# A change to a kernel

A Trainium2 kernel in raw Bass. Each change is traced through the code before it is run; then its result is given, and at the end why.

## The inputs

From the reference program:

~~~python
D_MODEL = 1024
BATCH = 1
SEQ = 1024
DEPTH = 1
CHUNK = 64
NORM_EPS = 1e-6
MIX_WIDTH = D_MODEL
POOL_WIDTH = MIX_WIDTH // 2
POOL_WINDOWS = (2, 4, 8, 16)
POOL_GROUPS = len(POOL_WINDOWS)
POOL_GROUP_DIM = POOL_WIDTH // POOL_GROUPS
GDN_HEAD_DIM = 128
GDN_WIDTH = MIX_WIDTH - POOL_WIDTH
GDN_HEADS = GDN_WIDTH // GDN_HEAD_DIM
CONV_WIDTH = 4
SPLIT_POINTS = (POOL_WIDTH, POOL_WIDTH + GDN_WIDTH, POOL_WIDTH + 2 * GDN_WIDTH, POOL_WIDTH + 3 * GDN_WIDTH, POOL_WIDTH + 4 * GDN_WIDTH, POOL_WIDTH + 4 * GDN_WIDTH + GDN_HEADS)
IN_PROJ_COLS = POOL_WIDTH + 4 * GDN_WIDTH + 2 * GDN_HEADS
PEER_HEADS = 8
PEER_N_KEYS = 128
PEER_N_EXPERTS = PEER_N_KEYS * PEER_N_KEYS
PEER_QUERY_DIM = 256
PEER_HALF = PEER_QUERY_DIM // 2
PEER_TOPK = 16
PEER_TOKEN_BLOCK = 128
kernel_name = "hybrid_pool_gdn_peer_block"
~~~

The reference program's inputs, by name, type and shape:

~~~text
x: float32 [1, 1024, 1024]
norm_mix_gain: float32 [1, 1024]
w_in: float32 [1, 1024, 2568]
conv_w: float32 [1, 4, 1536]
a_log: float32 [1, 4]
dt_bias: float32 [1, 4]
gdn_out_gain: float32 [1, 128]
w_pool: float32 [1, 4, 128, 128]
b_pool: float32 [1, 4, 128]
pool_scale: float32 [1, 512]
w_out: float32 [1, 1024, 1024]
norm_ffn_gain: float32 [1, 1024]
peer_w_query: float32 [1, 1024, 2048]
peer_sub_keys_1: float32 [1, 8, 128, 128]
peer_sub_keys_2: float32 [1, 8, 128, 128]
peer_expert_u: float32 [1, 16384, 1024]
peer_expert_v: float32 [1, 16384, 1024]
norm_final_gain: float32 [1024]
~~~

## The kernel

This version passes the check below. Parts that the changes do not touch are left out, as marked.

~~~python
from contextlib import ExitStack, contextmanager
import numpy as np
import concourse.bass as bass
from concourse import mybir
P = 128
SEQ, DM = 1024, 1024
TILES = SEQ // P
DB = DM // P
CHUNK = 64
HALF = 512
HEADS = 4
HD = 128
# ... lines 13 to 16 left out
PHEADS, NKEYS, TOPK = 8, 128, 16
QD = 2 * P
PICKS = PHEADS * TOPK
# ... lines 20 to 37 left out
class Chain:
    def __init__(self, engine, sem):
        self.engine, self.sem, self.base, self.n = engine, sem, 0, 0
    def mark(self, instruction):
        self.n += 1
        instruction.then_inc(self.sem, 1)
    def settle(self):
        self.engine.wait_ge(self.sem, self.base + self.n)
    def link(self, instruction):
        self.mark(instruction)
        self.settle()
# ... lines 49 to 59 left out
        self.ap, self.at = ap, 0
# ... lines 61 to 64 left out
def constants():
# ... lines 66 to 70 left out
    cols = [j == i, np.broadcast_to(np.arange(TOPK), (P, TOPK)), (j % CHUNK) == i[:, :CHUNK], np.ones((P, P)), level, same & (j <= i), same & (j > i)]
# ... lines 72 to 77 left out
def build(nc, a, out):
    F32, I32, U32 = mybir.dt.float32, mybir.dt.int32, mybir.dt.uint32
    ALU, ACT, AX = mybir.AluOpType, mybir.ActivationFunctionType, mybir.AxisListType
    PE, V, A, G = nc.tensor, nc.vector, nc.scalar, nc.gpsimd
    ds = bass.ds
    top = ExitStack()
    def sb(name, cols, dtype=F32):
# ... lines 85 to 91 left out
    def over_cols(ap, cols=P):
        return ap.unsqueeze(2).to_broadcast([ap.shape[0], ap.shape[1], cols])
    with top:
        bank = [top.enter_context(nc.psum_tensor(f"bank{n}", [P, HALF], F32))[:, :] for n in range(8)]
        vc = Chain(V, sem("vector_chain"))
# ... lines 97 to 100 left out
        stat = sb("stat", 32)
        eps_col = sb("eps_col", 1)
# ... lines 103 to 126 left out
        causal, after = masks[:, 0:P], masks[:, P:2 * P]
# ... lines 128 to 144 left out
        x_first_in, x_second_in, eps_set, const_in, wz_in, small_in, gains_in = (
            sem(n) for n in ("x_first_in", "x_second_in", "eps_set", "const_in", "wz_in", "small_in", "gains_in"))
# ... lines 147 to 150 left out
        PAIRS = TILES // 2
        def z_banks(p):
            return bank[(2, 6)[p % 2]], bank[(3, 7)[p % 2]], bank[4 + p % 2]
        with nc.Block() as block:
            @block.sync
            def _(sp):
# ... lines 157 to 160 left out
                sp.dma_start(wz, a["wz"]).then_inc(wz_in, 16)
# ... lines 162 to 173 left out
            def _(act):
                def root_mean(n):
                    if n > 1:
                        act.wait_ge(x_in[n - 2], 16)
                    A.activation(junk, x_all[:, ORDER[n] * DM:(ORDER[n] + 1) * DM], ACT.Square, accum_out=stat[:, n:n + 1]).then_inc(sq_made, 1)
                    act.wait_ge(ms_made, n + 1)
                    A.activation(stat[:, n + 16:n + 17], stat[:, n + 8:n + 9], ACT.Sqrt).then_inc(root_made, 1)
                def keep(n):
                    act.wait_ge(turned, n + 1)
                    if n > 3:
                        act.wait_ge(z_made, (n - 4) // 2 + 1)
                        act.wait_ge(hn_kept, n - 3)
                    A.activation(hn_tile[n % 4][:, 0:HALF], bank[0], ACT.Copy)
                    A.activation(hn_tile[n % 4][:, HALF:DM], bank[1], ACT.Copy).then_inc(tile_kept, 1)
                def keep_z(p):
# ... lines 189 to 191 left out
                    A.activation(z_all[:, t * HALF:t * HALF + 2 * P], first[:, 0:2 * P], ACT.Copy)
                    A.activation(ab_all[:, t * 8:t * 8 + 4], first[:, 2 * P:ZW], ACT.Copy)
                    A.activation(ab_all[:, t * 8 + 4:t * 8 + 8], second[:, 0:4], ACT.Copy)
                    A.activation(z_all[:, t * HALF + 2 * P:(t + 1) * HALF], second[:, 4:ZW], ACT.Copy)
                    t = ORDER[2 * p + 1]
                    A.activation(ab_all[:, t * 8:t * 8 + 8], other[:, 0:8], ACT.Copy).then_inc(z_kept, 1)
                act.wait_ge(eps_set, 1)
                A.activation(stat[:, 31:32], eps_col, ACT.Sqrt)
                act.wait_ge(x_first_in, 16)
# ... lines 201 to 207 stand in the diff
                    if n > 2 and n % 2 == 1:
                        keep_z((n - 3) // 2)
                keep_z(PAIRS - 1)
            @block.vector
            def _(dve):
                def mean(n):
                    dve.wait_ge(sq_made, n + 1)
                    V.tensor_scalar(stat[:, n + 8:n + 9], stat[:, n:n + 1], 1.0 / DM, EPS, ALU.mult, ALU.add).then_inc(ms_made, 1)
                def scale(n):
                    dve.wait_ge(root_made, n + 1)
                    V.reciprocal(stat[:, n + 24:n + 25], stat[:, n + 16:n + 17]).then_inc(rstd_made, 1)
                def norm(n):
# ... lines 220 to 222 left out
                    V.scalar_tensor_tensor(hn, x_all[:, ORDER[n] * DM:(ORDER[n] + 1) * DM], stat[:, n + 24:n + 25],
                                           gain_mix, ALU.mult, ALU.mult).then_inc(hn_made, 1)
                V.memset(eps_col, EPS).then_inc(eps_set, 1)
                mean(0)
                scale(0)
# ... lines 228 to 230 left out
                scale(1)
                for n in range(1, TILES):
                    norm(n)
                    if n + 1 < TILES:
                        mean(n + 1)
                        scale(n + 1)
            @block.tensor
            def _(pe):
                def turn(n):
                    pe.wait_ge(hn_made, n + 1)
                    if n > 0:
                        pe.wait_ge(tile_kept, n)
# ... lines 243 to 272 stand in the diff
            def _(pool):
                for n in range(TILES):
                    pool.wait_ge(tile_kept, n + 1)
                    t = ORDER[n]
                    to = (hn_t if t < FRONT else hn_now).rearrange("p (d s) -> p d s", d=DB)[:, :, t % FRONT * P:(t % FRONT + 1) * P]
                    G.tensor_copy(to, hn_tile[n % 4].rearrange("p (d s) -> p d s", d=DB)).then_inc(hn_kept, 1)
# ... lines 279 to 287 left out
        front_tile = work[:, lasting.at + DM:lasting.at + DM + HALF]
# ... lines 289 to 308 left out
        with nc.Block() as block:
# ... lines 310 to 375 left out
            def _(act):
# ... lines 377 to 409 left out
                A.activation(dec_end, bank[6][:, TH:2 * TH], ACT.Exp).then_inc(exps_done, 1)
                silu(0)
                for u in range(2, SOON):
# ... lines 413 to 415 left out
                    if 2 <= u < 4:
                        part = z_all[:, (u - 2) * DM:(u - 1) * DM]
                        A.activation(part, part, ACT.Silu).then_inc(z_silu, 1)
# ... lines 419 to 421 left out
            def _(dve):
# ... lines 423 to 456 left out
                def pool_out(g):
# ... lines 458 to 460 left out
                    V.tensor_scalar(pool_t[:, g * FS + P:(g + 1) * FS], bank[4 + g % 2][:, P:],
                                    b_pool[:, g:g + 1], pool_scale[:, g:g + 1], ALU.add, ALU.mult).then_inc(pool_kept, 1)
# ... lines 463 to 471 left out
                V.scalar_tensor_tensor(by_tile(log_dec), by_tile(sp_c), -1.0, over_tiles(stat[:, 0:HEADS]), ALU.mult, ALU.mult).then_inc(dec_made, 1)
# ... lines 473 to 491 left out
        mixed_out, x_tile_in = sem("mixed_out"), sem("x_tile_in")
        cut = Cut(work[:, lasting.at:])
        h_now, hf_tile = cut(DM), [cut(DM), cut(DM)]
        hf_t = cut(DM)
# ... lines 496 to 499 left out
        gates, gate_sum, gate_scale = cut(PICKS), cut(PHEADS), cut(PHEADS)
        val, ix, ix_f = cut(2 * TOPK), cut(2 * TOPK).bitcast(U32), cut(2 * TOPK)
        found, pos_f = cut(2 * TOPK), val
        same = cut(2 * TOPK * TOPK)
        left, pairs = same[:, 0:2 * P], same[:, 2 * P:4 * P]
# ... lines 505 to 511 stand in the diff
            def __init__(self, take, banks, stats):
                self.dec, self.row, self.solve, self.scores, self.v_beta, self.k_beta = (take(W) for _ in range(6))
                self.kept = take(3 * W)
                self.keys, self.q_dec, self.inv_t = (self.kept[:, n * W:(n + 1) * W] for n in range(3))
                self.half = [b[:, n * W:(n + 1) * W] for b in banks for n in range(2)]
                self.sums, self.means, self.roots, self.rstds = (o_stat[stats][:, 2 * n:2 * n + 2] for n in range(4))
# ... lines 518 to 520 left out
        keys_late = work[:, lasting.at + cut.at:lasting.at + cut.at + 2 * (PHEADS - FRONT_HEADS) * NKEYS]
# ... lines 522 to 524 left out
        first_gain, first_gain_in = over_hn(DM), sem("first_gain_in")
# ... lines 526 to 532 left out
        def pair(ap):
            return ap.rearrange("p (h c) -> p h c", h=2)
        def over_pair(ap):
            return ap.unsqueeze(1).to_broadcast([P, 2, P])
        def raw(u, kind):
# ... lines 538 to 540 left out
            return pair((at.q_dec, at.inv_t, at.keys)[kind])
        names = ("rhs_made", "rows_made", "kqv_in", "turned_kv", "diff_made", "exps_made", "inv_t_made", "inv_turned",
                 "queries_made", "inv_made", "lower_made", "kv_scaled", "prod_made", "prod_kept", "corr_made", "inv_done",
                 "level_done", "uw_made", "uw_kept", "ws_made", "v_new_made", "gain_made", "state_made", "o_made", "o_kept", "mean_made",
                 "root_made", "z_in", "gated", "gated_turned", "mixed_made")
        D = {n: sem("d_" + n) for n in names}
        names = ("hf_made", "hf_turned", "hf_kept", "scored", "picked", "gates_made", "gates_scaled", "used", "dot_made", "gelu_made",
                 "weights_made", "diag_made", "f_sumsq", "f_mean", "f_root", "out_made", "out_stored",
                 "mixed_in", "h_made", "scores_read", "n_sumsq", "n_mean", "n_root", "crossed", "straight", "ffn_gain", "fin_gain", "h_used")
        X = {n: sem("x_" + n) for n in names}
        names = ("weights_in", "w_pool_in", "projected", "raw_kept", "summed", "silu_made", "square_made",
                 "second", "root_made", "done", "stored")
# ... lines 553 to 559 stand in the diff
        FIRST_SLOT = (13, 45)
        WEIGHTS = 17 - BEGUN
        HALVES = 4 * PHEADS
        PROJECT = (75, 77, 80, 82)
        RESIDUAL, NEXT_SUM, NEXT_MEAN, NEXT_ROOT, QUERY, TURN, TURNED = 84, 85, 86, 87, 88, 89, 91
        FFN_GAIN, FIN_GAIN = 86, 8
        SCORES = (TOPK - 4, TOPK - 3)
# ... lines 567 to 571 left out
        low, high = slice(0, CHUNK), slice(CHUNK, P)
# ... lines 573 to 598 left out
        def half_weight(n):
            j, s, part = n // 4, n // 2 % 2, n % 2
# ... lines 601 to 606 left out
        def mixed_bank(t, half):
            return bank[half] if t > 0 else bank[7 - 5 * half]
        with nc.Block() as block:
            @block.gpsimd
            def _(pool):
                pool.wait_ge(w_score_kept, FRONT_HALVES)
                pool.wait_ge(D["mixed_made"], 2)
                pool.wait_ge(pool_stored, 16 * 4)
                for t in range(TILES):
                    for j in range(PHEADS):
                        pool.wait_ge(X["picked"], t * PHEADS + (j + 1))
# ... lines 618 to 622 left out
            def _(sp):
                def load_x(t):
# ... lines 625 to 634 left out
                    sp.dma_start(h_now, a["x"][t * P:(t + 1) * P, :]).then_inc(x_tile_in, 16)
                def load_pool(t):
# ... lines 637 to 640 left out
                    sp.dma_start(hf_tile[t % 2][:, 0:HALF], pool_tiles[t, :, :]).then_inc(X["mixed_in"], 16)
                def store(t):
                    sp.wait_ge(X["out_made"], t + 1)
                    sp.dma_start(out[t * P:(t + 1) * P, :], hf_tile[t % 2]).then_inc(X["out_stored"], 16)
                def load_query(n):
                    sp.dma_start(w_query[n], a["w_query"][n, :, :]).then_inc(w_query_in[n], 16)
                def load_late_heads(blocks):
                    sp.dma_start(w_score.rearrange("p (d k) -> p d k", d=DB)[:, blocks, FRONT_HEADS * QD:],
                                 a["w_late"].rearrange("p (d k) -> p d k", d=DB)[:, blocks, :]).then_inc(w_late_in, 16)
# ... lines 650 to 654 left out
                def load_z(u):
# ... lines 656 to 658 left out
                    sp.dma_start(place(u).k_beta, z_tiles[u // 2, u % 2, :, :]).then_inc(D["z_in"], 16)
# ... lines 660 to 665 left out
                sp.dma_start(first_gain, a["gain_ffn"].partition_broadcast(P)).then_inc(first_gain_in, 16)
# ... lines 667 to 696 left out
                sp.dma_start(out[SEQ - P:, 0:HALF], hf_tile[(TILES - 1) % 2][:, 0:HALF]).then_inc(X["out_stored"], 16)
                sp.wait_ge(X["out_made"], TILES)
                sp.dma_start(out[SEQ - P:, HALF:], hf_tile[(TILES - 1) % 2][:, HALF:]).then_inc(X["out_stored"], 16)
                sp.wait_ge(X["out_stored"], 16 * (TILES + 1))
            @block.scalar
            def _(act):
                def delta(s, u):
                    at = place(u)
                    if s == 2:
                        act.wait_ge(D["diff_made"], u + 1)
                        A.activation(at.dec, at.dec, ACT.Exp)
                        A.activation(at.row, at.half[0], ACT.Exp).then_inc(D["exps_made"], 1)
                    elif s == 5:
                        act.wait_ge(D["inv_turned"], u + 1)
                        act.wait_ge(D["queries_made"], u + 1)
                        A.activation(at.row, at.half[0], ACT.Copy).then_inc(D["inv_made"], 1)
                    elif s in range(6, 6 + 3 * NL, 3):
                        act.wait_ge(D["prod_made"], nth(u, s // 3 - 2, NL))
                        A.activation(at.dec, at.half[1], ACT.Copy).then_inc(D["prod_kept"], 1)
                    elif s == 21:
                        act.wait_ge(D["uw_made"], u + 1)
                        A.activation(at.v_beta, at.half[4], ACT.Copy)
                        A.activation(at.k_beta, at.half[5], ACT.Copy).then_inc(D["uw_kept"], 1)
                    elif s == 28:
                        act.wait_ge(D["o_made"], u + 1)
                        A.activation(at.solve, at.half[2], ACT.Copy)
                        for h in range(2):
                            m = A.activation(at.dec[:, h * P:(h + 1) * P], at.half[2][:, h * P:(h + 1) * P], ACT.Square,
                                             accum_out=at.sums[:, h:h + 1])
                        m.then_inc(D["o_kept"], 1)
                    elif s == 31:
                        act.wait_ge(D["mean_made"], u + 1)
                        A.activation(at.roots, at.means, ACT.Sqrt).then_inc(D["root_made"], 1)
                    elif s == 34:
# ... lines 731 to 734 left out
                        A.activation(hf_tile[n % 2][:, HALF + u % 2 * W:HALF + (u % 2 + 1) * W], turn_place(u), ACT.Copy,
                                     scale=out_gain).then_inc(D["mixed_made"], 1)
                def keep_weights(n):
                    j, s, part, at = half_weight(n)
# ... lines 739 to 744 left out
                    to = w_score.rearrange("p (d k) -> p d k", d=DB)[:, 4 * part:4 * part + 4, j * QD + s * P:j * QD + (s + 1) * P]
                    A.activation(to, at.rearrange("p (d k) -> p d k", d=4), ACT.Copy).then_inc(w_score_kept, 1)
                def keep_pool(u, at):
# ... lines 748 to 750 left out
                    A.activation(old, at[:, FS - old.shape[1]:], ACT.Copy)
                    A.activation(raw_front[u % 2][:, PAD:], at, ACT.Copy).then_inc(raw_kept, 1)
                def turned(t):
                    act.wait_ge(X["hf_turned"], t + 1)
                    A.activation(hf_t[:, 0:HALF], bank[0], ACT.Copy)
                    A.activation(hf_t[:, HALF:DM], bank[1], ACT.Copy).then_inc(X["hf_kept"], 1)
# ... lines 757 to 763 stand in the diff
                        cols = slice(half * HALF, (half + 1) * HALF)
                        A.activation(hf_tile[t % 2][low, cols], low_sum[half][high], ACT.Copy)
                        A.activation(hf_tile[t % 2][high, cols], high_sum[half][low], ACT.Copy).then_inc(X["crossed"], 1)
                def final_sum(t):
                    act.wait_ge(X["straight"], t + 1)
                    act.wait_ge(X["h_used"], min(t + 2, TILES))
                    A.activation(h_now, hf_tile[t % 2], ACT.Square, accum_out=f_stat[:, 0:1]).then_inc(X["f_sumsq"], 1)
                def final_root(t):
                    act.wait_ge(X["f_mean"], t + 1)
                    A.activation(f_stat[:, 2:3], f_stat[:, 1:2], ACT.Sqrt).then_inc(X["f_root"], 1)
                def next_sum(t):
                    act.wait_ge(X["h_made"], t + 1)
                    A.activation(hf_tile[t % 2], h_now, ACT.Square, accum_out=n_stat[:, 0:1]).then_inc(X["n_sumsq"], 1)
                def next_root(t):
                    act.wait_ge(X["n_mean"], t + 1)
                    A.activation(n_stat[:, 2:3], n_stat[:, 1:2], ACT.Sqrt).then_inc(X["n_root"], 1)
                def load_unit(w):
                    tile, j = GROWN_AT[w] // PHEADS, GROWN_AT[w] % PHEADS
# ... lines 782 to 792 left out
                def finish_unit(m, k):
                    i = GROWTH[m]
                    if k == 2 and i < Z_UNIT:
                        act.wait_ge(U["summed"], sums(m + 1))
                        if i < 12:
# ... lines 798 to 800 left out
                            if i < 8:
                                act.wait_ge(U["silu_made"], silus(m + 1))
                                A.activation(raw_now[:, PAD:], unit_now[:, 0:PW], ACT.Square).then_inc(U["square_made"], 1)
                    if k == 5 and i < 8:
                        act.wait_ge(U["second"], seconds(m + 1))
                        A.activation(sum_now[:, PAD:], bank[2], ACT.Sqrt, bias=eps_col).then_inc(U["root_made"], 1)
# ... lines 807 to 817 left out
                def begin_unit(w, k):
# ... lines 819 to 821 left out
                    if k == 11:
# ... lines 823 to 831 left out
                        else:
# ... lines 833 to 837 left out
                            A.activation(raw_now[:, PAD:], bank[2], ACT.Copy).then_inc(U["raw_kept"], 1)
# ... lines 839 to 858 left out
                def gated_identity(q):
# ... lines 860 to 862 left out
                    if q < (TILES - 1) * PICKS:
                        act.wait_ge(X["used"], USED0 + q + 1 - DIAGS)
                        A.activation(diag[k % DIAGS], pair_ident, ACT.Copy, scale=gates[:, ds(j * TOPK + k, 1)]).then_inc(X["weights_made"], 1)
                    else:
                        act.wait_ge(X["used"], USED0 + max(q + 1 - DIAGS // 2, (TILES - 1) * PICKS - DIAGS + 2 * (q % 4) + 2))
                        A.activation(whole_diag[k % (DIAGS // 2)], ident, ACT.Copy, scale=gates[:, ds(j * TOPK + k, 1)]).then_inc(X["weights_made"], 1)
                def pick(t, j, k):
# ... lines 870 to 873 left out
                    act.wait_ge(X["weights_made"], n)
                    of = diag[k % DIAGS] if t < TILES - 1 else whole_diag[k % (DIAGS // 2)]
                    A.activation(of, of, ACT.Copy, scale=scored_gelu[:, k:k + 1]).then_inc(X["diag_made"], 1)
                    if n + 1 < TILES * PICKS:
                        gated_identity(n + 1)
# ... lines 879 to 900 stand in the diff
                gated_identity(0)
                gated_identity(1)
                for t in range(TILES):
                    last = t == TILES - 1
                    for q in range(PICKS):
                        j, k = q // TOPK, q % TOPK
                        pick(t, j, k)
                        unit(t * PHEADS + j, k)
                        for n in late_halves(t, q - 1):
                            keep_weights(n)
                        if k == 9 and not (last and j == PHEADS - 1):
                            gate(t * PHEADS + (j + 1), (j + 1) % PHEADS)
# ... lines 913 to 923 left out
                        if last and q == 104:
                            act.wait_ge(X["fin_gain"], TILES)
                            act.wait_ge(X["scored"], TILES * PHEADS)
                            A.activation(hf_t[:, 0:HALF], bank[0], ACT.Copy)
                            A.activation(hf_t[:, HALF:], bank[1], ACT.Copy).then_inc(last_gain, 1)
# ... lines 929 to 933 left out
                for half in range(2):
                    act.wait_ge(*((first_sum, 1) if half == 0 else (X["used"], USED0 + TILES * PICKS)))
                    cols = slice(half * HALF, (half + 1) * HALF)
# ... lines 937 to 940 left out
            def _(dve):
                def delta(s, u):
# ... lines 943 to 946 left out
                    if s == 0:
# ... lines 948 to 955 left out
                        V.tensor_tensor(pair(at.row), over_pair(ident), over_cols(beta[:, two]), ALU.mult).then_inc(D["rhs_made"], 1)
                    elif s == 1:
                        dve.wait_ge(D["rows_made"], u + 1)
                        vc.link(V.tensor_tensor(pair(at.dec), pair(at.half[0]), over_cols(log_sum[:, two]), ALU.subtract))
                        V.scalar_tensor_tensor(pair(at.dec), causal_only, 0.0, pair(at.dec), ALU.is_gt, ALU.mult).then_inc(D["diff_made"], 1)
                    elif s == 3:
# ... lines 962 to 969 left out
                        V.tensor_tensor(pair(at.inv_t), over_pair(ident), pair(at.inv_t), ALU.subtract).then_inc(D["inv_t_made"], 1)
                    elif s == 4:
                        V.tensor_copy(at.ends.rearrange("p (h c) -> p h c", h=2),
                                      at.row.rearrange("p (h c k) -> p h c k", h=2, c=2)[:, :, :, CHUNK - 1])
                        V.scalar_tensor_tensor(pair(at.q_dec), raw(u, 0), Q_SCALE, pair(at.row), ALU.mult, ALU.mult).then_inc(D["queries_made"], 1)
# ... lines 975 to 980 left out
                    elif s == 6:
                        V.tensor_tensor(pair(at.keys), pair(at.half[4]), over_cols(dec_end[:, two]), ALU.mult).then_inc(D["kv_scaled"], 1)
# ... lines 983 to 990 left out
                    elif s in (23, 27):
                        c = (s - 23) // 4
                        of = slice(c * CHUNK, (c + 1) * CHUNK)
# ... lines 994 to 996 left out
                    elif s in (25, 29):
# ... lines 998 to 1003 left out
                        for h in range(2):
                            cols = slice(h * P, (h + 1) * P)
                            m = V.scalar_tensor_tensor(new[:, cols], old[:, cols], at.ends[:, 2 * h + c:2 * h + c + 1],
                                                       at.half[1][:, cols], ALU.mult, ALU.add)
                        m.then_inc(D["state_made"], 1)
# ... lines 1009 to 1020 stand in the diff
                def pool_step(g, i):
                    u, window = 12 + g, POOL_WINDOWS[g]
                    if i == 0:
                        dve.wait_ge(raw_kept, u + 1)
                    else:
                        vc.settle()
                    if i <= g:
                        src, dst = raw_front[u % 2] if i == 0 else y[(i - 1) % 2], y[i % 2]
                        vc.mark(V.tensor_tensor(dst[:, PAD:], src[:, PAD:], src[:, PAD - (1 << i):PAD + FS - (1 << i)], ALU.add))
                    elif i == g + 1:
                        dve.wait_ge(pooled, g - 1)
                        vc.mark(V.scalar_tensor_tensor(diff[g % 2], y[g % 2][:, PAD:], 1.0 / window, raw_front[u % 2][:, PAD:], ALU.mult, ALU.subtract))
                    elif i == g + 2:
                        vc.mark(V.tensor_tensor(diff[g % 2][:, 0:PAD], y[g % 2][:, PAD:2 * PAD], inv_count[:, g * PAD:(g + 1) * PAD], ALU.mult))
# ... lines 1035 to 1037 left out
                def pool_out(g, at):
# ... lines 1039 to 1041 left out
                    V.tensor_scalar(pool_t[:, g * FS + P:(g + 1) * FS], at[:, P:],
                                    b_pool[:, g:g + 1], pool_scale[:, g:g + 1], ALU.add, ALU.mult).then_inc(pool_kept, 1)
                def residual(t):
# ... lines 1045 to 1049 left out
                    m.then_inc(X["h_made"], 1)
                def next_mean(t):
                    dve.wait_ge(X["n_sumsq"], t + 1)
                    V.tensor_scalar(n_stat[:, 1:2], n_stat[:, 0:1], 1.0 / DM, EPS, ALU.mult, ALU.add).then_inc(X["n_mean"], 1)
                def query(t):
                    dve.wait_ge(X["n_root"], t + 1)
                    vc.link(V.reciprocal(n_stat[:, 3:4], n_stat[:, 2:3]))
                    dve.wait_ge(X["ffn_gain"], t)
                    for half in range(2):
                        cols = slice(half * HALF, (half + 1) * HALF)
                        m = V.scalar_tensor_tensor(hf_tile[t % 2][:, cols], h_now[:, cols], n_stat[:, 3:4], bank[half], ALU.mult, ALU.mult)
                    m.then_inc(X["hf_made"], 1)
# ... lines 1062 to 1076 left out
                def search(k, n, jp):
                    three = same.rearrange("p (k i) -> p k i", i=TOPK)
                    if k < 8:
                        piece, part = k // 2 % 2, k // 4 * 2 + k % 2
                        of = slice(piece * TOPK, (piece + 1) * TOPK)
                        if k == 0:
                            dve.wait_ge(*((X["scored"], n + 1) if n > 0 else (B["scored_half"], 1)))
                        if k == 2:
                            vc.settle()
                            if n == 0:
                                dve.wait_ge(X["scored"], 1)
# ... lines 1088 to 1107 left out
                    elif k == 14:
                        vc.settle()
                        for h in range(2):
                            part = three[:, h * TOPK:(h + 1) * TOPK, :]
                            m = V.tensor_tensor(part, part, ix_f[:, h * TOPK:(h + 1) * TOPK].unsqueeze(1).to_broadcast([P, TOPK, TOPK]), ALU.mult)
                        vc.mark(m)
                    else:
                        vc.settle()
                        vc.link(V.tensor_reduce(found, three, AX.X, ALU.add))
                        V.scalar_tensor_tensor(picks[:, ds(jp * TOPK, TOPK)], found[:, 0:TOPK], float(NKEYS),
                                               found[:, TOPK:], ALU.mult, ALU.add).then_inc(X["picked"], 1)
                        dve.wait_ge(X["picked"], n + 1)
                def gate(n, j):
                    dve.wait_ge(X["gates_made"], n + 1)
                    vc.link(V.reciprocal(gate_scale[:, ds(j, 1)], gate_sum[:, ds(j, 1)]))
                    part = gates[:, ds(j * TOPK, TOPK)]
                    V.tensor_scalar(part, part, gate_scale[:, ds(j, 1)], None, ALU.mult).then_inc(X["gates_scaled"], 1)
                def take_sum(t):
                    h = hf_tile[t % 2]
                    for half in range(2):
                        cols = slice(half * HALF, (half + 1) * HALF)
# ... lines 1129 to 1132 left out
                def final_mean(t):
                    dve.wait_ge(X["f_sumsq"], t + 1)
                    V.tensor_scalar(f_stat[:, 1:2], f_stat[:, 0:1], 1.0 / DM, EPS, ALU.mult, ALU.add).then_inc(X["f_mean"], 1)
                def final_out(t):
# ... lines 1137 to 1142 left out
                    for half in range(2):
                        cols = slice(half * HALF, (half + 1) * HALF)
# ... lines 1145 to 1149 left out
                def unit(head, k):
# ... lines 1151 to 1158 left out
                    if is_pool(m) and k == 5:
# ... lines 1160 to 1162 left out
                        V.tensor_scalar(unit_now[:, 0:PW], bank[2], b_pool[:, g:g + 1], pool_scale[:, g:g + 1], ALU.add, ALU.mult).then_inc(U["done"], 1)
# ... lines 1164 to 1187 left out
                    if step == 0 and first_of_tile:
                        dve.wait_ge(X["h_used"], head // PHEADS + 1)
                        dve.wait_ge(X["f_sumsq"], head // PHEADS)
# ... lines 1191 to 1203 left out
                for s in range(STEPS):
# ... lines 1205 to 1210 left out
                        pool_step(2, n - 9)
                    if n == 16:
                        pool_out(2, bank[2])
                    if 17 <= n < 24:
                        pool_step(3, n - 17)
# ... lines 1216 to 1237 stand in the diff
                    for q in range(PICKS):
                        j, k = q // TOPK, q % TOPK
                        n = t * PHEADS + j
                        dve.wait_ge(got[k % RING], (n * TOPK + k) // RING * 16 + 16)
                        row = ring[k % RING][:, 0:DM]
                        V.tensor_tensor_reduce(out=row, in0=row, in1=hf_tile[t % 2], scale=1.0, scalar=0.0, op0=ALU.mult, op1=ALU.add,
                                               accum_out=dots[:, k:k + 1]).then_inc(X["dot_made"], 1)
                        if n + AHEAD < TILES * PHEADS:
                            search(k, n + AHEAD, (j + AHEAD) % PHEADS)
# ... lines 1247 to 1270 left out
            def _(pe):
# ... lines 1272 to 1276 left out
                def delta(s, u):
                    at = place(u)
                    mine = state[:, u % 2 * W:(u % 2 + 1) * W]
                    if s == 0:
                        pe.wait_ge(D["rhs_made"], u + 1)
                        if u == 2:
                            pe.wait_ge(w_score_kept, HALVES)
# ... lines 1284 to 1324 left out
                    elif s == 20:
# ... lines 1326 to 1328 left out
                        two(at.half[5], at.k_beta, at.inv_t).then_inc(D["uw_made"], 1)
                    elif s == 21:
# ... lines 1331 to 1333 left out
                        two(at.half[0], at.k_beta, mine).then_inc(D["ws_made"], 1)
                    elif s == 25:
                        pe.wait_ge(D["state_made"], nth(u, 0, 2))
                        two(at.half[0], at.k_beta, at.row).then_inc(D["ws_made"], 1)
                    elif s in (23, 27):
# ... lines 1339 to 1341 left out
                        for h in range(2):
                            cols = slice(h * P, (h + 1) * P)
                            m = PE.matmul(at.half[1][:, cols], at.keys[of, cols], at.dec[of, cols], start=True, stop=True)
                        m.then_inc(D["gain_made"], 1)
                        if c == 1:
                            for h in range(2):
                                cols = slice(h * P, (h + 1) * P)
# ... lines 1349 to 1358 left out
                def weight_product(n):
                    j, s, part, at = half_weight(n)
# ... lines 1361 to 1425 left out
                def turn(t):
                    pe.wait_ge(X["hf_made"], t + 1)
                    for d in range(DB):
                        m = PE.transpose(bank[d // 4][:, (d % 4) * P:(d % 4 + 1) * P], hf_tile[t % 2][:, d * P:(d + 1) * P], ident)
                    m.then_inc(X["hf_turned"], 1)
                def project(t, part):
# ... lines 1432 to 1435 left out
                    if part > 1:
                        pe.wait_ge(D["mixed_made"], 2 * t + part - 1)
                    blocks = ([(0, d) for d in range(4)], [(1, d) for d in range(4)],
# ... lines 1439 to 1453 left out
                def pool_product(g, at):
                    pe.wait_ge(sums_made, 12 + g + 1)
                    pe.wait_ge(raw_kept, 12 + g + 1)
                    if g == 3:
                        pe.wait_ge(w_score_kept, 4)
                    PE.matmul(at, w_pool[:, g * P:(g + 1) * P], diff[g % 2], start=True, stop=True).then_inc(pooled, 1)
                def first_pool(step):
                    if step == 0:
                        pe.wait_ge(w_out_in, 16)
                        pe.wait_ge(pool_kept, 4)
                        pe.wait_ge(w_score_kept, 4)
# ... lines 1465 to 1467 left out
                def head(n, j, blocks=range(DB)):
                    if blocks[0] == 0:
                        if n > 0:
                            pe.wait_ge(X["scores_read"], n)
                        if n < PHEADS:
                            pe.wait_ge(w_score_kept, 4 * n + 4)
# ... lines 1474 to 1481 left out
                    if blocks[-1] == DB - 1:
                        m.then_inc(X["scored"], 1)
# ... lines 1484 to 1498 left out
                        first_pool(s - FIRST_POOL)
                for half in range(2):
                    for d in range(4, DB):
                        if half == 0 and d % 2 == 0:
                            pe.wait_ge(D["mixed_made"], d // 2 - 1)
# ... lines 1504 to 1523 stand in the diff
                    head(n, n)
                for t in range(TILES):
                    last = t == TILES - 1
                    if t > 0:
                        pe.wait_ge(X["straight"], t)
                        pe.wait_ge(X["crossed"], 2 * t)
                    for q in range(PICKS):
# ... lines 1531 to 1534 left out
                        if last:
                            if q == 0:
                                pe.wait_ge(X["h_made"], t + 1)
                                for half in range(2):
                                    m = PE.matmul(low_sum[half], ident, h_now[:, half * HALF:(half + 1) * HALF], start=True, stop=False)
# ... lines 1540 to 1547 left out
                        elif q == 1:
                            pe.wait_ge(X["h_made"], t + 1)
                            for half in range(2):
                                cols = slice(half * HALF, (half + 1) * HALF)
# ... lines 1552 to 1580 left out
                        if k in SCORES and n < TILES * PHEADS:
                            part = SCORES.index(k)
                            if part == 0 and j + 1 + AHEAD == PHEADS:
                                pe.wait_ge(X["hf_kept"], t + 2)
# ... lines 1585 to 1632 left out
~~~

## The check

Each version is built for the chip and then run in the instruction-level simulator with its race detector on. The run must end, and the outputs must be finite and agree with the reference within bounds. A version can fail by a data race, a semaphore race, a deadlock, NaN or inf, wrong values, a read of memory that it has not written, or a refusal by the build. The simulator fills memory that was never written with NaN and refuses most reads of bytes that still belong to an earlier tile.

## Change 1, to the kernel above

~~~diff
--- before.py
+++ after.py
@@ -201,7 +201,11 @@
                 root_mean(0)
                 act.wait_ge(x_second_in, 16)
                 root_mean(1)
-                for n in range(TILES):
+                keep(0)
+                keep(1)
+                root_mean(2)
+                root_mean(3)
+                for n in range(2, TILES):
                     keep(n)
                     if n + 2 < TILES:
                         root_mean(n + 2)
@@ -243,30 +247,35 @@
                     for d in range(DB):
                         m = PE.transpose(bank[d // 4][:, (d % 4) * P:(d % 4 + 1) * P], hn[:, d * P:(d + 1) * P], ident)
                     m.then_inc(turned, 1)
-                def project_z(p, half):
-                    if half == 0:
+                def project_z(p, blocks):
+                    if blocks[0] == 0:
                         pe.wait_ge(tile_kept, 2 * p + 2)
                         if p > 1:
                             pe.wait_ge(z_kept, p - 1)
                     first, second, other = z_banks(p)
-                    for d in range(half * 4, half * 4 + 4):
+                    for d in blocks:
                         at = hn_tile[2 * p % 4][:, d * P:(d + 1) * P]
                         w = wz[:, 2 * d * ZW:2 * (d + 1) * ZW]
                         PE.matmul(first[:, 0:ZW], at, w[:, 0:ZW], start=(d == 0), stop=(d == DB - 1))
                         PE.matmul(second[:, 0:ZW], at, w[:, ZW:], start=(d == 0), stop=(d == DB - 1))
                         m = PE.matmul(other[:, 0:8], hn_tile[(2 * p + 1) % 4][:, d * P:(d + 1) * P], w[:, 2 * P:2 * P + 8], start=(d == 0), stop=(d == DB - 1))
-                    if half == 1:
+                    if blocks[-1] == DB - 1:
                         m.then_inc(z_made, 1)
                 pe.wait_ge(const_in, 32)
                 turn(0)
                 turn(1)
+                pe.wait_ge(wz_in, 16)
+                project_z(0, range(0, 4))
                 turn(2)
-                pe.wait_ge(wz_in, 16)
-                for p in range(PAIRS):
-                    project_z(p, 0)
+                project_z(0, range(4, 6))
+                turn(3)
+                project_z(0, range(6, DB))
+                turn(4)
+                for p in range(1, PAIRS):
+                    project_z(p, range(0, 4))
                     if 2 * p + 3 < TILES:
                         turn(2 * p + 3)
-                    project_z(p, 1)
+                    project_z(p, range(4, DB))
                     if 2 * p + 4 < TILES:
                         turn(2 * p + 4)
             @block.gpsimd
@@ -505,7 +514,7 @@
         pos, pos_hl = cut(TOPK).bitcast(U32), found.bitcast(U32)
         dots, scored_gelu = cut(TOPK), cut(TOPK)
         state = cut(HEADS * P)
-        f_stat, n_stat, last_sum = stat[:, 0:4], stat[:, 4:8], stat[:, 8:9]
+        f_stat, n_stat, last_sum, first_rstd = stat[:, 0:4], stat[:, 4:8], stat[:, 8:9], stat[:, 9:10]
         ring = [ring_mem[:, n * 2 * DM:(n + 1) * 2 * DM] for n in range(RING)]
         NL, Q_SCALE, W = len(LEVELS), HD ** -0.5, 2 * P
         class Places:
@@ -553,7 +562,7 @@
         U = {n: sem("u_" + n) for n in names}
         got = [sem(f"got{n}") for n in range(RING)]
         first_half, last_gain, first_sum = sem("first_half_out"), sem("last_gain_kept"), sem("first_half_summed")
-        begin_names = ("mixed_half", "h_half", "hf_half", "turned_half", "kept_half", "scored_half")
+        begin_names = ("mixed_half", "h_half", "hf_half", "turned_half", "kept_half", "scored_half", "square_half")
         B = {n: sem("b_" + n) for n in begin_names}
         key_product, w_score_kept, state_zero = sem("key_product"), sem("w_score_kept"), sem("state_zero")
         STEPS = 35
@@ -757,7 +766,10 @@
                 def gate(n, j):
                     act.wait_ge(X["picked"], n + 1)
                     part = gates[:, ds(j * TOPK, TOPK)]
-                    A.activation(part, part, ACT.Exp, accum_out=gate_sum[:, ds(j, 1)]).then_inc(X["gates_made"], 1)
+                    if n < PHEADS:
+                        A.activation(part, part, ACT.Exp, scale=first_rstd, accum_out=gate_sum[:, ds(j, 1)]).then_inc(X["gates_made"], 1)
+                    else:
+                        A.activation(part, part, ACT.Exp, accum_out=gate_sum[:, ds(j, 1)]).then_inc(X["gates_made"], 1)
                 def cross(t):
                     act.wait_ge(X["used"], t * PICKS + (USED0 + PICKS))
                     for half in range(2):
@@ -879,22 +891,25 @@
                 for s in range(STEPS):
                     delta(s, 0)
                     delta(s, 1)
+                    if s == 26:
+                        A.activation(f_stat[:, 2:3], eps_col, ACT.Sqrt)
                     if s == 8 - BEGUN:
                         keep_pool(14, bank[2])
                     if s == 16 - BEGUN:
                         keep_pool(15, bank[7])
                     if WEIGHTS <= s < WEIGHTS + 4:
                         keep_weights(s - WEIGHTS)
-                for half in range(2):
-                    cols = slice(half * HALF, (half + 1) * HALF)
-                    act.wait_ge((B["h_half"], X["h_made"])[half], 1)
-                    m = A.activation(hf_tile[0][:, cols], h_now[:, cols], ACT.Square, accum_out=(n_stat[:, 0:1], last_sum)[half])
-                m.then_inc(X["n_sumsq"], 1)
+                act.wait_ge(B["h_half"], 1)
+                A.activation(hf_tile[1][:, HALF:], h_now[:, 0:HALF], ACT.Square, accum_out=n_stat[:, 0:1]).then_inc(B["square_half"], 1)
+                act.wait_ge(B["turned_half"], 1)
+                A.activation(hf_t[:, 0:HALF], bank[0], ACT.Copy).then_inc(B["kept_half"], 1)
+                act.wait_ge(X["h_made"], 1)
+                act.wait_ge(B["square_half"], 1)
+                A.activation(hf_tile[1][:, HALF:], h_now[:, HALF:], ACT.Square, accum_out=last_sum).then_inc(X["n_sumsq"], 1)
+                act.wait_ge(X["hf_turned"], 1)
+                A.activation(hf_t[:, HALF:], bank[1], ACT.Copy).then_inc(X["hf_kept"], 1)
                 act.wait_ge(X["n_mean"], 1)
                 A.activation(n_stat[:, 2:3], n_stat[:, 1:2], ACT.Sqrt, scale=1.0 / DM, bias=eps_col).then_inc(X["n_root"], 1)
-                for half in range(2):
-                    act.wait_ge((B["turned_half"], X["hf_turned"])[half], 1)
-                    A.activation(hf_t[:, half * HALF:(half + 1) * HALF], bank[half], ACT.Copy).then_inc((B["kept_half"], X["hf_kept"])[half], 1)
                 for n in range(4, FRONT_HALVES):
                     keep_weights(n)
                 gate(0, 0)
@@ -1009,12 +1024,12 @@
                     elif s == 30:
                         dve.wait_ge(D["o_kept"], u + 1)
                         V.tensor_scalar(at.means, at.sums, 1.0 / HD, EPS, ALU.mult, ALU.add).then_inc(D["mean_made"], 1)
+                        dve.wait_ge(D["z_in"], 16 * max(u + 1, 2))
+                        vc.mark(V.tensor_tensor(at.solve, at.solve, at.k_beta, ALU.mult))
                     elif s == 32:
                         dve.wait_ge(D["root_made"], u + 1)
                         vc.link(V.reciprocal(at.rstds, at.roots))
-                        vc.link(V.tensor_tensor(pair(at.solve), pair(at.solve), over_cols(at.rstds), ALU.mult))
-                        dve.wait_ge(D["z_in"], 16 * max(u + 1, 2))
-                        V.tensor_tensor(at.solve, at.solve, at.k_beta, ALU.mult).then_inc(D["gated"], 1)
+                        V.tensor_tensor(pair(at.solve), pair(at.solve), over_cols(at.rstds), ALU.mult).then_inc(D["gated"], 1)
                 def lower(n, u):
                     at = place(u)
                     V.scalar_tensor_tensor(pair(at.dec), over_pair(level), float(n + 2), pair(at.solve), ALU.is_equal, ALU.mult).then_inc(D["lower_made"], 1)
@@ -1216,22 +1231,23 @@
                     if n == 25:
                         pool_out(3, bank[2])
                 dve.wait_ge(x_tile_in, 16)
+                dve.wait_ge(first_gain_in, 16)
                 for half in range(2):
                     dve.wait_ge((B["mixed_half"], mixed_out)[half], 1)
-                    h = h_now[:, half * HALF:(half + 1) * HALF]
-                    V.tensor_tensor(h, mixed_bank(0, half), h, ALU.add).then_inc((B["h_half"], X["h_made"])[half], 1)
+                    cols = slice(half * HALF, (half + 1) * HALF)
+                    V.tensor_tensor(h_now[:, cols], mixed_bank(0, half), h_now[:, cols], ALU.add).then_inc((B["h_half"], X["h_made"])[half], 1)
+                    dve.wait_ge((B["h_half"], X["h_made"])[half], 1)
+                    V.tensor_tensor(hf_tile[0][:, cols], h_now[:, cols], first_gain[:, cols], ALU.mult).then_inc(B["hf_half"], 1)
                 dve.wait_ge(X["n_sumsq"], 1)
                 V.tensor_tensor(n_stat[:, 1:2], n_stat[:, 0:1], last_sum, ALU.add).then_inc(X["n_mean"], 1)
-                dve.wait_ge(X["n_root"], 1)
-                vc.link(V.reciprocal(n_stat[:, 3:4], n_stat[:, 2:3]))
-                dve.wait_ge(first_gain_in, 16)
-                for half in range(2):
-                    cols = slice(half * HALF, (half + 1) * HALF)
-                    V.scalar_tensor_tensor(hf_tile[0][:, cols], h_now[:, cols], n_stat[:, 3:4], first_gain[:, cols],
-                                           ALU.mult, ALU.mult).then_inc((B["hf_half"], X["hf_made"])[half], 1)
                 for n in range(AHEAD):
                     for k in range(TOPK):
                         search(k, n, n)
+                        if n == 0 and k == 1:
+                            dve.wait_ge(X["n_root"], 1)
+                            vc.link(V.reciprocal(first_rstd, n_stat[:, 2:3]))
+                            dve.wait_ge(X["hf_turned"], 1)
+                            V.tensor_scalar(hf_tile[0], hf_tile[0], first_rstd, None, ALU.mult).then_inc(X["hf_made"], 1)
                 gate(0, 0)
                 for t in range(TILES):
                     last = t == TILES - 1
@@ -1504,20 +1520,26 @@
                         m = PE.matmul(mixed_bank(0, half), hf_tile[0][:, d * P:(d + 1) * P],
                                       w_out[:, d * DM + half * HALF:d * DM + (half + 1) * HALF], start=False, stop=(d == DB - 1))
                     m.then_inc((B["mixed_half"], mixed_out)[half], 1)
-                for half in range(2):
-                    pe.wait_ge((B["hf_half"], X["hf_made"])[half], 1)
+                def turn_half(half):
+                    pe.wait_ge(B["hf_half"], half + 1)
                     for d in range(half * 4, half * 4 + 4):
                         m = PE.transpose(bank[half][:, (d % 4) * P:(d % 4 + 1) * P], hf_tile[0][:, d * P:(d + 1) * P], ident)
                     m.then_inc((B["turned_half"], X["hf_turned"])[half], 1)
-                for piece in range(2):
-                    for d in range(DB):
+                def first_head(piece, blocks):
+                    for d in blocks:
                         if piece == 0 and d % 4 == 0:
                             pe.wait_ge((B["kept_half"], X["hf_kept"])[d // 4], 1)
-                        if piece == 0 and d == 0:
-                            pe.wait_ge(w_score_kept, 4)
                         m = PE.matmul(first_scores[piece], hf_t[:, d * P:(d + 1) * P],
                                       w_score[:, d * (PHEADS * QD) + piece * P:d * (PHEADS * QD) + (piece + 1) * P], start=(d == 0), stop=(d == DB - 1))
-                    m.then_inc((B["scored_half"], X["scored"])[piece], 1)
+                    if d == DB - 1:
+                        m.then_inc((B["scored_half"], X["scored"])[piece], 1)
+                turn_half(0)
+                pe.wait_ge(w_score_kept, 4)
+                pe.wait_ge(X["h_made"], 1)
+                first_head(0, range(0, 2))
+                turn_half(1)
+                first_head(0, range(2, DB))
+                first_head(1, range(DB))
                 for n in range(4, FRONT_HALVES):
                     weight_product(n)
                 for n in range(1, AHEAD + 1):
~~~

### Trace

1. The hunks, in order.
 - ACT, block one: `keep(0)`, `keep(1)`, `root_mean(2)`, `root_mean(3)`, then the loop from 2. Touches hn_tile, banks 0 and 1, tile_kept, sq_made.
 - PE, block one: `project_z(p, blocks)`; pair 0 is cut into blocks 0-3, 4-5, 6-7 around turn(2), turn(3), turn(4). Banks 0-4.
 - `first_rstd = stat[:, 9:10]`; new semaphore `square_half`.
 - ACT `gate`: `scale=first_rstd` for n < 8.
 - ACT, in the steps: Sqrt into f_stat[:, 2:3] at s == 26; after the steps: squares write hf_tile[1][:, HALF:]; the hf_t copies precede the root.
 - DVE delta: the product with k_beta moves to s == 30, the rstd product stays at 32.
 - DVE: hf_tile[0] = h * gain, scaled in place after search step 1; hf_made moves there.
 - PE: `turn_half`, `first_head`, interleaved, with a wait on h_made.

2. Can block one's ACT and PE orders lock? turn(1) needs hn_made 2 and tile_kept 1; keep(0) gives the latter. norm(1) comes before mean(2) on DVE, so keep(1) does not need root_mean(2). Then `project_z(0, range(0, 4))` needs tile_kept 2, given by keep(1). turn(2) needs hn_made 3: root_mean(2) follows keep(1). turn(3) needs tile_kept 3 (keep(2)) and hn_made 4 (root_mean(3)). Blocks 6-7 raise z_made to 1. turn(4) needs tile_kept 4 (keep(3)) and hn_made 5; root_mean(4) precedes keep(3). No cycle at the start.

3. Middle and last trips: keep(4) overwrites hn_tile[0] under z_made >= 1 and hn_kept >= 1, so all three pieces of pair 0 have read it. At p=1, turn(5) needs tile_kept 5 and turn(6) tile_kept 6; keep(6) wants z_made 2, issued before turn(6). At p=2, z_kept 1 comes from keep_z(0) after keep(3), and turn(7) sits between its pieces. p=3 wants tile_kept 8 and z_kept 2, the latter from keep_z(1) at n=5. Pair 0 accumulates in banks 2, 3, 4, while transposes use banks 0 and 1. A transpose's clear covers only its own bank, as the Trainium skill's PSUM page states, so the split sums survive.

4. Is it arithmetically right to score an unnormalised tile 0? hf_t now holds (h * gain) transposed, without rstd. The scores are matmuls of it, and a positive per-token factor does not change a top-k. `A.activation(part, part, ACT.Exp, scale=first_rstd, ...)` restores the factor before the exponential, with scale applied before the function. The range n < PHEADS is exactly tile 0's eight heads; tile 1 goes through `query`, which normalises by `n_stat[:, 3:4]`. The dots still need a normalised hf_tile[0], which the in-place `tensor_scalar` supplies.

5. Who writes first_rstd before ACT reads it? `vc.link(V.reciprocal(first_rstd, n_stat[:, 2:3]))` runs at n=0, k=1 and settles. The first pick is raised at k=15, and ACT's gate(0, 0) waits `X["picked"]` >= 1. The operand is a [P, 1] fp32 pointer, legal for both engines. f_stat has columns 0-3, n_stat 4-7, last_sum 8, so column 9 is outside all three; o_stat's place is left out.

6. Start of the tail, by hand. DVE: mixed_half, add, h_half 1, waits for it, then the gain product gives hf_half 1. PE: turn_half(0) gives turned_half 1. ACT: the first square, then the bank 0 copy gives kept_half 1. DVE: mixed_out, h_made 1, hf_half 2. PE: w_score_kept 4, h_made 1, blocks 0-1, then turn_half(1) on hf_half 2 gives hf_turned 1. ACT: second square gives n_sumsq 1, bank 1 copy gives hf_kept 1. PE completes piece 0: scored_half 1. DVE meanwhile adds the sums: n_mean 1, and ACT's Sqrt gives n_root 1. DVE search k=0 needs scored_half; k=1 then needs n_root and hf_turned, neither of which depends on anything later on DVE. The chain is acyclic. Both hf_half increments come from DVE in order, so a wait for 1 has one first increment.

7. Does DVE overwrite hf_tile[0] while PE still reads it for the mixed product? After mixed_half, PE's half 1 reads blocks `range(4, DB)`, columns 512-1023. DVE's first write covers columns 0-511; its second waits mixed_out. The in-place scaling waits `X["hf_turned"]` 1, after both transposes. That transpose itself waited hf_half 2, so DVE's read-after-write is ordered too.

8. Nobody now waits for hf_made 1 before the dots read hf_tile[0]; is the same-engine read safe? The skill's VectorE page warns that a following op can read stale data without a semaphore. Here many marked and settled search instructions follow on the in-order queue, and `dve.wait_ge(X["picked"], n + 1)` waits for a later DVE instruction. VectorE is strict FIFO, so that covers it; the dots also come after gate's `vc.link`.

9. The squares' scratch, hf_tile[1][:, HALF:]: load_pool writes only `[:, 0:HALF]`. The ACT mixed copies for u=2 and 3 land in the upper half of hf_tile[1], but after ACT has waited n_mean, which follows n_sumsq. The two squares are separated by `act.wait_ge(B["square_half"], 1)`. Accumulators n_stat[:, 0:1] and last_sum are both complete at n_sumsq.

10. PSUM of the new PE order. turn_half(0) writes bank 0 while DVE may read the second mixed bank, which is `bank[7 - 5]` = bank 2; tile 0's first is bank 7. `pe.wait_ge(X["h_made"], 1)` keeps first_scores from starting before both are read, replacing what hf_made used to imply. ACT reads bank 0 before kept_half, and PE waits for that at d=0; bank 1 likewise at d=4. first_scores' banks are left out, but PE still holds kept_half before its first write there, and turn_half(1) touches bank 1 alone. Later weight products follow PE's hf_kept wait.

11. Delta 30 and 32: the k_beta product reads at.solve after `D["o_kept"]`, and k_beta after z_in. For u=0 the count is 32, so both loads must land before mean_made of u=1 is issued. Does load_z(1) wait for that? Its lines 656-658 are left out. k_beta's last printed PE reader is the ws_made product at s == 25, and DVE has finished step 29 for both units, so nothing shown closes a loop. At 32, `vc.link(V.reciprocal(...))` settles the marked product before the rstd product reads at.solve. The factors commute. Means come from at.sums, not at.solve, so the earlier product does not disturb them.

12. The Sqrt at s == 26 writes f_stat[:, 2:3] from eps_col, set in block one. The last printed reader of columns 0-3 before it, the log_dec line, is in block two; final_root rewrites the column far later. `first_gain_in` is now waited for earlier; its DMA is issued before sp's later part, though a preceding sp wait is not visible.

13. Weighing: no printed line yields a race, cycle or wrong value. The riskiest access is the in-place scaling of hf_tile[0], closed by `dve.wait_ge(X["hf_turned"], 1)` before it and by the settled search after it. The residual risk is a hang through load_z's unseen wait or an overlap with column 9. The forecast is a pass.

Verdict before the run: it passes the check (chance of passing: 77 in 100).

### Result

The version passed the check. It also gave the right result on a Trainium2 chip.

## Why change 1 passed

A near version failed with a data race:

~~~text
PsumBankConflict: PSUM bank conflict (core 0): PE WRITE(bank2) and the earlier DVE READ(bank2) both use PSUM bank 2, partitions 0-31, and nothing orders them: the earlier instruction is DVE instruction #211 and engine PE is only synchronized with DVE instructions through #210.
Prior Instruction I-13838 : DVE TensorTensor wait:S[mixed_out]>=1 out=[dt.float32@work_set+954:[[8864, 128], [1, 512]]] in=[dt.float32@bank2_set:[[512, 128], [1, 512]], dt.float32@work_set+954:[[8864, 128], [1, 512]]] op=AluOpType.add  update:S[x_h_made]++1
[cut]
~~~

From that version to this one:

~~~diff
--- before.py
+++ after.py
@@ -1536,4 +1536,5 @@
                 turn_half(0)
                 pe.wait_ge(w_score_kept, 4)
+                pe.wait_ge(X["h_made"], 1)
                 first_head(0, range(0, 2))
                 turn_half(1)
~~~

The likeliest break is PSUM bank 2. For tile 0, `mixed_bank(0, half)` is `bank[7 - 5 * half]`, so DVE's second add reads bank 2 and then raises `X["h_made"]`.

The change lets PE begin `first_head(0, range(0, 2))` before that half's `turn_half(1)`. What PE has waited for between the mixed product and that point, apart from h_made, is hf_half 1 (in `turn_half(0)`), w_score_kept 4 and, inside `first_head`, kept_half 1. All of these can be met before the second add has read bank 2. Before the change, both transposes came first, behind hf_half and hf_made, which DVE raised only after both adds and n_root.

`pe.wait_ge(X["h_made"], 1)` now supplies that order. The near version lacks only this line. Its message names the DVE add (`update:S[x_h_made]++1`, instruction #211) as the reader of bank 2, with PE synchronized only through #210. Likely #210 is the first gain product, which raises hf_half, and the PE writer is the first `first_head` matmul. The part of the message shown prints neither instruction, and the assignment of `first_scores` is left out.

The rule that two engines may not use one bank and quadrant unordered comes from the message; the Trainium skill's PSUM page agrees.

The trace in hindsight. The deciding step is 10: it has h_made keep `first_scores` from starting before banks 7 and 2 have been read. Its further clause, that PE "still holds kept_half before its first write there", is true but protects nothing in bank 2, since, on DVE's side, kept_half follows nothing later than hf_half 1. Step 13 put the in-place scaling first as the riskiest access; the near run shows the bank 2 order failing once its line is gone, while removal of the hf_turned wait is not run. Steps 5, 9, 11 and 12 leaned on left-out lines (o_stat, the mixed copies' n, load_z, sp's order). The pass settles the doubts about a hang in load_z and an overlap with column 9 for the simulator; the chip run gave the right result separately.

To carry over. When a matmul is moved ahead of a wait that used to stand before it, check whether the waits still in front of it cover the last read of its PSUM bank by another engine, here the second residual add.
